# A change to a kernel

A Trainium2 kernel in Tile. Each change is traced through the code before it is run; then its result is given, and at the end why.

## The inputs

From the reference program:

~~~python
D_MODEL = 1024
BATCH = 1
SEQ = 1024
DEPTH = 2
N_MIXERS = 2
N_MLSTM_LAYERS = (DEPTH + N_MIXERS - 1) // N_MIXERS
N_ATTN_LAYERS = DEPTH // N_MIXERS
MLSTM_HEADS = 4
MLSTM_QK_DIM = D_MODEL // (2 * MLSTM_HEADS)
MLSTM_V_DIM = D_MODEL // MLSTM_HEADS
MLSTM_CHUNK = 128
MLSTM_N_GATES = 4 * MLSTM_HEADS
MLSTM_IN_WIDTH = 2 * MLSTM_HEADS * MLSTM_QK_DIM + 2 * D_MODEL + MLSTM_N_GATES
FGATE_BIAS_LO = 3.0
FGATE_BIAS_HI = 6.0
ATTN_HEAD_DIM = 64
ATTN_Q_HEADS = D_MODEL // ATTN_HEAD_DIM
ATTN_KV_HEADS = 4
ATTN_GROUP = ATTN_Q_HEADS // ATTN_KV_HEADS
WINDOW = 128
ATTN_BLOCK = 128
ATTN_IN_WIDTH = (ATTN_Q_HEADS + 2 * ATTN_KV_HEADS) * ATTN_HEAD_DIM
ROPE_THETA = 10000.0
D_FF = -(-(8 * D_MODEL) // (3 * 256)) * 256
EPS = 1e-6
kernel_name = "bidir_mlstm_swa_hybrid_trunk"
_drawn_inputs = setup_inputs
def setup_inputs(seed: int = 0) -> dict:
    key = jax.random.key(seed)
    ks = jax.random.split(key, 16)
    f32 = jnp.float32
    def w(k, shape, fan_in):
        return jax.random.normal(k, shape, f32) * (fan_in ** -0.5)
    x = jax.random.normal(ks[0], (BATCH, SEQ, D_MODEL), f32)
    positions = jnp.broadcast_to(jnp.arange(SEQ, dtype=jnp.int32), (BATCH, SEQ))
    norm_mix_w = 1.0 + 0.02 * jax.random.normal(ks[1], (DEPTH, D_MODEL), f32)
    norm_ffn_w = 1.0 + 0.02 * jax.random.normal(ks[2], (DEPTH, D_MODEL), f32)
    norm_final_w = 1.0 + 0.02 * jax.random.normal(ks[3], (D_MODEL,), f32)
    mlstm_w_in = w(ks[4], (N_MLSTM_LAYERS, D_MODEL, MLSTM_IN_WIDTH), D_MODEL)
    fbias = jnp.linspace(FGATE_BIAS_LO, FGATE_BIAS_HI, MLSTM_HEADS, dtype=f32)
    base = jnp.stack([jnp.zeros_like(fbias), fbias, jnp.zeros_like(fbias), fbias], axis=0)
    mlstm_b_gate = (base[None] + 0.1 * jax.random.normal(ks[5], (N_MLSTM_LAYERS, 4, MLSTM_HEADS), f32)
                    ).reshape(N_MLSTM_LAYERS, MLSTM_N_GATES)
    mlstm_norm_w = 1.0 + 0.02 * jax.random.normal(ks[6], (N_MLSTM_LAYERS, D_MODEL), f32)
    mlstm_w_out = w(ks[7], (N_MLSTM_LAYERS, D_MODEL, D_MODEL), D_MODEL)
    attn_w_in = w(ks[8], (N_ATTN_LAYERS, D_MODEL, ATTN_IN_WIDTH), D_MODEL)
    attn_sink = 0.5 * jax.random.normal(ks[9], (N_ATTN_LAYERS, ATTN_Q_HEADS), f32)
    attn_w_out = w(ks[10], (N_ATTN_LAYERS, ATTN_Q_HEADS * ATTN_HEAD_DIM, D_MODEL), ATTN_Q_HEADS * ATTN_HEAD_DIM)
    ffn_w_in = w(ks[11], (DEPTH, D_MODEL, 2 * D_FF), D_MODEL)
    ffn_w_out = w(ks[12], (DEPTH, D_FF, D_MODEL), D_FF)
    return {"x": x, "positions": positions, "norm_mix_w": norm_mix_w, "norm_ffn_w": norm_ffn_w,
            "norm_final_w": norm_final_w, "mlstm_w_in": mlstm_w_in, "mlstm_b_gate": mlstm_b_gate,
            "mlstm_norm_w": mlstm_norm_w, "mlstm_w_out": mlstm_w_out, "attn_w_in": attn_w_in,
            "attn_sink": attn_sink, "attn_w_out": attn_w_out, "ffn_w_in": ffn_w_in,
            "ffn_w_out": ffn_w_out}
def setup_inputs(seed=0):
    import zlib
    import numpy as np
    out = dict(_drawn_inputs(seed))
    spreads = {}
    factors = {'norm_ffn_w': 2.905,
     'norm_final_w': 8.987,
     'mlstm_norm_w': 4.691,
     'attn_sink': 64.0,
     'attn_w_in': 2.725,
     'attn_w_out': 2.731}
    for name, (base, spread) in spreads.items():
        noise = np.random.default_rng([zlib.crc32(name.encode()), seed]).standard_normal(out[name].shape)
        drawn = base * np.exp(spread * noise) if base else spread * noise
        out[name] = __import__('jax').numpy.asarray(drawn.astype(out[name].dtype))
    for name, factor in factors.items():
        out[name] = (out[name] * factor).astype(out[name].dtype)
    return out
~~~

## The kernel

This version passes the check below. Parts that the changes do not touch are left out, as marked.

~~~python
import math
from contextlib import ExitStack, contextmanager
from fractions import Fraction
import numpy as np
import concourse.bass as bass
import concourse.tile as tile
from concourse import mybir
from concourse._compat import with_exitstack
from concourse.masks import make_identity
F32 = mybir.dt.float32
F32R = mybir.dt.float32r
I32 = mybir.dt.int32
# ... lines 13 to 16 left out
P = 128
S = 1024
D = 1024
KT = D // P
HALF = 512
# ... lines 22 to 25 left out
DFF = 2816
NF = DFF // P
EPS = 1e-6
NEG = -3.0e38
SLAB = 2 * S
UNIT = 1032
N_UNITS = 46
FF_CHUNKS = ((0, 6), (6, 14), (14, 22))
# ... lines 34 to 38 left out
def _pieces(n, bits):
    rest = Fraction("6.28318530717958647692528676655900576839433879875021164194988918461563281257")
    out = []
    for _ in range(n):
# ... lines 43 to 56 left out
class Pair:
    def __init__(self, tiles):
        self.tiles = tiles
    def __getitem__(self, key):
        rows, cols = key
        a, b = cols.start or 0, cols.stop or SLAB
        i = a // S
        assert b <= (i + 1) * S, (a, b)
        return self.tiles[i][rows, a - i * S:b - i * S]
class Trunk:
    def __init__(self, ctx, tc, h):
        self.tc, self.nc, self.h = tc, tc.nc, h
        self.n = 0
        pool = lambda name, bufs: ctx.enter_context(tc.tile_pool(name=name, bufs=bufs))
        self.const = pool("const", 1)
        self.sl = pool("sl", N_UNITS)
        dram = ctx.enter_context(tc.tile_pool(name="keep", bufs=1, space=DRAM))
        self.ykeep = [dram.tile([P, SLAB], F32, name=f"ykeep{i}") for i in range(6)]
        self.hkeep = [[dram.tile([P, S], F32, name=f"hkeep{i}_{f}") for f in range(NF)] for i in range(2)]
        self.gkeep = dram.tile([4, NH, S], F32, name="gkeep")
        self.xkeep = dram.tile([P, KT, S], F32, name="xkeep")
        self.rkeep = dram.tile([4, 64, P], F32, name="rkeep")
        self.bounce = [dram.tile([4, 4, 32, S], F32, name=f"bounce{i}") for i in range(5)]
        self.pending = None
        self.cut_tiles = []
        self.tiles = self.feed(self.sources())
    def nm(self, s):
# ... lines 84 to 94 stand in the diff
    def slab(self, dtype=F32, name="slab"):
        return Pair([self.unit(dtype, name) for _ in range(2)])
    def t(self, shape, dtype, tag, bufs):
        return self.tmp.tile(shape, dtype, name=self.nm(tag), tag=tag, bufs=bufs)
    def t2(self, dtype=F32):
        return self.t([P, HALF], dtype, "t2", self.n_t2)
    def bank(self, tag):
        return self.ps.tile([P, HALF], F32, name=self.nm(tag), tag=tag, bufs=self.banks[tag])
    def setup(self):
        nc, c = self.nc, self.const
        self.nw = c.tile([P, 6, KT], F32, name="nw")
        nc.sync.dma_start(self.nw, self.h["norms"])
        next(self.tiles)
        self.ident = c.tile([P, P], F32, name="ident")
        make_identity(nc, self.ident)
        self.ones_r = c.tile([P, P], F32R, name="ones")
# ... lines 111 to 114 left out
    def sources(self):
# ... lines 116 to 123 left out
        for i in range(2):
            for f in range(NF):
                ffn[i] += cols(h["ffn_in"][i, f])
            for f0, f1 in FF_CHUNKS:
                ffn[i] += [h["ffn_out"][i, d, :, f0 * P:f1 * P] for d in range(KT)]
# ... lines 129 to 134 left out
    def feed(self, srcs):
        def load(i):
            if i >= len(srcs):
                return
            n = srcs[i].shape[-1]
            raw = self.unit(name="raw")[:, :n]
            self.nc.sync.dma_start(raw, srcs[i])
            ready.append((raw, n))
        ready = []
        load(0)
        yield
        for j in range(1, AHEAD):
            load(j)
        for i in range(len(srcs)):
            load(i + AHEAD)
            yield ready.pop(0)
    def cut(self, fast=False):
        nc = self.nc
        r, n = next(self.tiles)
        hi, lo = self.unit(F32R, "wh")[:, :n], self.unit(F32R, "wl")[:, :n]
# ... lines 155 to 160 left out
    def w(self, fast=False):
        return self.cut_tiles.pop() if self.cut_tiles else self.cut(fast=fast)
    def ahead(self):
        if not self.cut_tiles:
            self.cut_tiles.append(self.cut())
    def split(self, hi, lo, src, eng=None):
        self.nc.scalar.activation(hi, src, AF.Copy)
        (eng or self.nc.vector).tensor_tensor(lo, src, hi.bitcast(F32), op=ALU.subtract)
    def split_scaled(self, hi, lo, src, scale):
        self.nc.scalar.activation(hi, src, AF.Copy, scale=scale)
        self.nc.vector.scalar_tensor_tensor(
            lo, src, scale, hi.bitcast(F32), op0=ALU.mult, op1=ALU.subtract
        )
# ... lines 174 to 180 left out
    def product(self, pairs, done, n, rows=P, cols=HALF, bank="mm"):
        st = {}
        def part(i):
            if i == 0:
                p = pairs()
                st["ps"] = self.bank(bank)[:rows, :cols]
                st["jobs"] = three(p[:-1]) + three(p[-1:])
            jobs = st["jobs"]
            for j in range(len(jobs) * i // n, len(jobs) * (i + 1) // n):
                l, r = jobs[j]
                self.nc.tensor.matmul(st["ps"], lhsT=l, rhs=r, start=j == 0, stop=j == len(jobs) - 1)
            if i == n - 1:
                done(st["ps"])
        return [lambda i=i: part(i) for i in range(n)]
    def load_x(self, src):
        self.x = [self.unit(name="x") for _ in range(KT)]
        for half in range(2):
# ... lines 198 to 200 left out
    def keep_x(self, d):
        self.nc.scalar.dma_start(self.xkeep[:, d, :], self.x[d])
# ... lines 203 to 206 left out
    def norm_begin(self, which, kind="plain"):
        self.which = which
        self.seen = [0, 0]
        self.kind = kind
        self.R = self.const.tile([P, S], F32, name=self.nm("R"), tag="R", bufs=1)
        self.rcol = self.const.tile([P, NC], F32, name=self.nm("rcol"), tag="rcol", bufs=1)
        if kind == "plain":
            self.hn = [[None] * KT for _ in range(2)]
# ... lines 215 to 217 left out
        o = half * HALF
        return self.hn[0][k][:, o:o + HALF], self.hn[1][k][:, o:o + HALF]
    def norm_split(self, d, half):
        if half == 0:
            for i, name in enumerate(("hnh", "hnl")):
                self.hn[i][d] = self.unit(F32R, name)
        self.split_scaled(*self.hnv(d, half), self.xv(d, half), self.nw[:, self.which, d:d + 1])
    def norm_square(self, d, half):
        nc = self.nc
        x, acc = self.xv(d, half), self.Rv(half)
        n = self.seen[half]
        self.seen[half] += 1
        if n == 0:
            nc.scalar.activation(acc, x, AF.Square)
            return
        sq = self.t2()
# ... lines 234 to 239 stand in the diff
        a, b = (self.slab() for _ in range(2))
        for d in range(KT):
            x = self.xv(d, half)
            sq = (b if d % 2 else a)[:, d // 2 * HALF:(d // 2 + 1) * HALF]
            if half and d < 6:
                nc.scalar.activation(sq, x, AF.Square)
            else:
                G.tensor_tensor(sq, x, x, op=ALU.mult)
        V.tensor_tensor(a[:, :S], a[:, :S], b[:, :S], op=ALU.add)
        G.tensor_tensor(a[:, S:], a[:, S:], b[:, S:], op=ALU.add)
        yield
        V.tensor_tensor(a[:, :S], a[:, :S], a[:, S:], op=ALU.add)
        V.tensor_tensor(self.Rv(half), a[:, :HALF], a[:, HALF:S], op=ALU.add)
        yield
    def norm_add(self, d, half):
        if self.kind == "plain":
            self.norm_split(d, half)
        self.norm_square(d, half)
    def norm_forms(self, i):
        nc = self.nc
        V, A, G = nc.vector, nc.scalar, nc.gpsimd
        xa, xb = self.x[i], self.x[i + 4]
        wa, wb = (self.nw[:, self.which, d:d + 1] for d in (i, i + 4))
# ... lines 263 to 268 stand in the diff
        V.tensor_tensor(t12[:, lo_], ya[:, hi_], ya[:, lo_], op=ALU.subtract)
# ... lines 270 to 282 stand in the diff
            "t1": two(f12, lo_), "t2": two(f12, hi_), "t3": two(f34, lo_), "t4": two(f34, hi_),
        })
    def rsqrt(self, out, ss, n, tag, w):
        nc = self.nc
        v = self.t([P, w], F32, tag + "v", 2)
        g = self.t([P, w], F32, tag + "g", 2)
        nc.vector.tensor_scalar(v, ss, 1.0 / n, EPS, op0=ALU.mult, op1=ALU.add)
        nc.gpsimd.tensor_tensor(out, v, self.mhalf[:, :w], op=ALU.pow)
        for _ in range(2):
            nc.vector.scalar_tensor_tensor(g, out, -0.5, out, op0=ALU.mult, op1=ALU.mult)
            nc.vector.tensor_tensor(g, g, v, op=ALU.mult)
            nc.vector.scalar_tensor_tensor(out, g, 1.5, out, op0=ALU.add, op1=ALU.mult)
    def norm_sums(self, half):
        nc = self.nc
        pss = self.bank("mx")
        acc = self.Rv(half)
# ... lines 299 to 303 left out
    def spread(self, t, n):
        nc = self.nc
        hi, lo = (self.t2(F32R)[:, :n] for _ in range(2))
# ... lines 307 to 313 left out
        rb = self.bank("mx")[:, :n]
        nc.tensor.matmul(rb, lhsT=self.ones_r, rhs=hi, start=True, stop=False)
        nc.tensor.matmul(rb, lhsT=self.ones_r, rhs=lo, start=False, stop=True)
        nc.scalar.activation(self.R[:, t:t + n], rb, AF.Copy)
# ... lines 318 to 320 left out
    def last_add(self, d, t, n, po):
# ... lines 322 to 324 left out
        acc = self.R[:, t:t + n]
        if d == 0:
            nc.scalar.activation(acc, x, AF.Square)
            return
        sq = self.t2()[:, :n]
        nc.scalar.activation(sq, x, AF.Square)
        if d < KT - 1:
            nc.gpsimd.tensor_tensor(acc, acc, sq, op=ALU.add)
        else:
            self.sq = sq
    def last_sums(self, t, n):
        nc = self.nc
        pss = self.bank("mx")
        m, c = n // P, t // P
        for j in range(m):
            o = slice(t + j * P, t + (j + 1) * P)
            nc.tensor.matmul(pss[:, j:j + 1], lhsT=self.R[:, o], rhs=self.ones[:, 0:1], start=True, stop=False)
            nc.tensor.matmul(
                pss[:, j:j + 1], lhsT=self.sq[:, j * P:(j + 1) * P], rhs=self.ones[:, 0:1], start=False, stop=True
            )
        self.rsqrt(self.rcol[:, c:c + m], pss[:, :m], D, "n", m)
    def last_out(self, t, n):
# ... lines 347 to 349 left out
        o = [o] + [self.slab() for _ in range(KT // m - 1)]
        f = [o[k // m][:, k % m * n:(k % m + 1) * n] for k in range(KT)]
        w = [self.nw[:, self.which, k:k + 1] for k in range(KT)]
# ... lines 353 to 356 left out
        R = self.R[:, t:t + n]
        for k in range(KT):
            if k in late:
                nc.gpsimd.tensor_tensor(f[k], f[k], R, op=ALU.mult)
# ... lines 361 to 367 left out
    def settle(self):
        if self.pending:
            self.pending.pop(0)()
    def Rv(self, half):
        return self.R[:, half * HALF:(half + 1) * HALF]
    def dense_pairs(self, w, half, m=P):
        hi, lo = w
        return [((hi[:, k * m:(k + 1) * m], lo[:, k * m:(k + 1) * m]), self.hnv(k, half)) for k in range(KT)]
    def dense(self, w, half, m=P, bank="mm"):
        box = []
        for f in self.product(lambda: self.dense_pairs(w, half, m), box.append, 1, rows=m, bank=bank):
            f()
        return box[0]
    def v_parts(self, done):
        st = {}
        def part(c, j, n, i):
            if (c, j, i) == (0, 0, 0):
                st["w"] = [self.w(True), self.w(True)]
            half, o = c // 4, (c % 4) * P
            if j == 0 and i == 0:
                st[c] = self.bank("mm")[:, :DV]
            w = st["w"][j]
            pairs = []
            for k in range(4):
                x, e = self.hnv(4 * j + k, half), k * DV
                pairs.append(((x[0][:, o:o + P], x[1][:, o:o + P]), (w[0][:, e:e + DV], w[1][:, e:e + DV])))
            jobs = three(pairs)
            for a in range(len(jobs) * i // n, len(jobs) * (i + 1) // n):
                l, r = jobs[a]
                self.nc.tensor.matmul(
                    st[c], lhsT=l, rhs=r, start=j == 0 and a == 0, stop=j == 1 and a == len(jobs) - 1
                )
            if j == 1 and i == n - 1:
                done(c, st[c])
# ... lines 402 to 435 stand in the diff
            c = slice(k * P, (k + 1) * P)
            l, r = out[left], f[right]
            for a, b in ((0, 0), (0, 1), (1, 0)):
                self.nc.tensor.matmul(
# ... lines 440 to 507 stand in the diff
            if last:
                self.norm_begin(which, "final" if final else "plain")
            ahead = [] if last else list(range(*FF_CHUNKS[ci + 1]))
            def product(po, w, t, n):
                jobs = []
                for k in range(f1 - f0):
                    c = slice(k * P, (k + 1) * P)
                    jobs += three([((w[0][:, c], w[1][:, c]), tuple(h[:, t:t + n] for h in hs[f0 + k]))])
                for j, (l, r) in enumerate(jobs):
                    nc.tensor.matmul(po, lhsT=l, rhs=r, start=j == 0, stop=j == len(jobs) - 1)
            if last and final:
                ws = []
                parts = ((0, HALF), (HALF, 256), (HALF + 256, 256))
                for j, (t, n) in enumerate(parts):
                    for d in range(KT):
                        if j == 0:
                            ws.append(self.w())
                        po = self.bank("mm")[:, :n]
                        product(po, ws[d], t, n)
                        self.last_add(d, t, n, po)
                        if j and d == 0:
                            self.last_sums(*parts[j - 1])
                        if j and d == 2:
                            self.last_out(*parts[j - 1])
                self.last_sums(*parts[-1])
                self.last_out(*parts[-1])
                return
            for d in range(KT):
                w = self.w()
                for half in range(2):
                    po = self.bank("mm")
                    product(po, w, half * HALF, HALF)
                    if half == 0:
                        self.ahead()
                    x = self.xv(d, half)
                    V.tensor_tensor(x, x, po, op=ALU.add)
# ... lines 544 to 551 stand in the diff
    def out_pair(self, ys, last=False):
        nc = self.nc
        st = {}
        def piece(e, half):
            d = D_ORDER[e]
            def pairs():
                if e % 2 == 0 and half == 0:
                    st["w"] = self.w()
                if e % 2 == 1 and half == 0 and not (last and e == KT - 1):
                    self.ahead()
                w = st["w"]
                c = (e % 2) * HALF
                return [
                    (
                        (w[0][:, c + (2 * j + k) * P:c + (2 * j + k + 1) * P], w[1][:, c + (2 * j + k) * P:c + (2 * j + k + 1) * P]),
                        (y[half][:, k * HALF:(k + 1) * HALF], y[half][:, S + k * HALF:S + (k + 1) * HALF]),
                    )
                    for j, y in enumerate(ys) for k in range(2)
                ]
# ... lines 571 to 582 stand in the diff
        raw = self.slab()
        for j in range(2):
            self.nc.sync.dma_start(raw[:, j * S:(j + 1) * S], kept[:, j * S:(j + 1) * S])
        def halves():
            for half in range(2):
                t = self.slab(F32R)
                for j in range(2):
                    o = j * HALF
                    self.split(
                        t[:, o:o + HALF], t[:, S + o:S + o + HALF],
                        raw[:, j * S + half * HALF:j * S + (half + 1) * HALF], self.nc.vector if j else self.nc.gpsimd,
                    )
                y.append(t)
        return halves
    def gates(self):
        nc, h, c = self.nc, self.h, self.rows_pool
        V, A, T = nc.vector, nc.scalar, nc.tensor
        w = self.w()
        bg = c.tile([16, 1], F32, name="bg")
        A.dma_start(bg, h["bgate"])
        rows = self.rows_pool.tile([P, SLAB], F32R, name="rows")
        nc.gpsimd.memset(rows.bitcast(F32), 0.0)
        E = self.t2()[:, :P]
# ... lines 606 to 615 left out
        yield
        ps = []
        for half in range(2):
            ps.append(self.dense(w, half, 16, "pn"))
            yield
        for half in range(2):
            d = gr[:16, half * HALF:(half + 1) * HALF]
            V.tensor_tensor(d, ps[half], self.Rv(half)[:16], op=ALU.mult)
            V.tensor_scalar(d, d, bg, None, op0=ALU.add)
        A.dma_start(self.gkeep.rearrange("k h s -> (k h) s"), gr[:16, :S])
        tl = self.slab()
        gi = iter(range(16))
        tile_ = lambda: (lambda o: tl[:Q, o * P:(o + 1) * P])(next(gi))
        I, F, a, e, z, z2, p, b, M, it = (tile_() for _ in range(10))
        for dst, j in ((F, 2), (I, 0)):
            nc.sync.dma_start(dst, self.gkeep[j:j + 2].rearrange("d h (c l) -> (d h c) l", l=P))
        yield
        V.scalar_tensor_tensor(a, F, -1.0, F, op0=ALU.mult, op1=ALU.max)
        A.activation(e, a, AF.Exp, scale=-1.0)
        V.tensor_scalar(a, e, 2.0, None, op0=ALU.add)
        V.reciprocal(z2, a)
        V.tensor_tensor(z, e, z2, op=ALU.mult)
        V.tensor_tensor(z2, z, z, op=ALU.mult)
# ... lines 639 to 641 left out
        V.scalar_tensor_tensor(p, p, 1.0, z, op0=ALU.add, op1=ALU.mult)
        V.tensor_scalar(F, F, 0.0, None, op0=ALU.min)
# ... lines 644 to 660 left out
        V.tensor_tensor(am, bl, cl, op=ALU.add)
        yield
        pt = self.bank("mx")
# ... lines 664 to 677 left out
        yield
        pm = self.bank("mx")
        T.matmul(pm[:Q, 0:1], lhsT=row[:, 3 * Q:], rhs=self.ones[0:1, 0:1], start=True, stop=True)
        V.tensor_copy(mp, pm[:Q, 0:1])
        V.tensor_tensor(ml, mp, cl, op=ALU.max)
        V.tensor_scalar(nml, ml, -1.0, None, op0=ALU.mult)
        V.tensor_scalar(M, cm, mp, None, op0=ALU.max)
        rw = self.unit(F32R)[:Q, :4 * P].rearrange("p (j l) -> p j l", l=P)
        A.activation(rw[:, 0], M, AF.Copy, scale=-1.0)
        V.scalar_tensor_tensor(rw[:, 1], M, -1.0, rw[:, 0].bitcast(F32), op0=ALU.mult, op1=ALU.subtract)
        A.activation(it, M, AF.Exp, bias=mp, scale=-1.0)
        self.split(rw[:, 2], rw[:, 3], it)
        nc.sync.dma_start(self.rkeep.rearrange("j p l -> p j l"), rw.bitcast(F32))
        for j in range(2):
            for d in range(2):
                r0 = 64 * j + 32 * d
                (nc.sync if d else A).dma_start(
# ... lines 695 to 697 left out
        self.nM, self.it = rows[:, :S], rows[:, S:]
        A.activation(u[:, 1], u[:, 0], AF.Exp, bias=nml)
        V.tensor_tensor(e, b, M, op=ALU.add)
        A.activation(u[:, 2], e, AF.Exp, scale=-1.0)
        yield
        pc = self.bank("mx")
        for j in range(3):
            T.transpose(pc[:, j * Q:(j + 1) * Q], u[:, j], self.ident[:Q, :Q])
        self.col = c.tile([P, 3, Q], F32, name="col")
        V.tensor_copy(self.col.rearrange("p a b -> p (a b)"), pc[:, :3 * Q])
        sp = sm[:, 2:3]
        A.activation(sp, mp, AF.Exp, bias=nml)
        V.tensor_scalar(e[:, :Q], self.ident[:Q, :Q], sp, None, op0=ALU.mult)
        pd = self.bank("mx")
# ... lines 712 to 714 left out
    def cidx(self, c, d, hh):
        return 32 * d + hh * NC + c
    def m_in(self, hh, t):
        nc, h = self.nc, self.h
        V, A = nc.vector, nc.scalar
        st = {}
        def feature(unit, w, half):
            dst = lambda: t["qk" if unit == 0 else "so"][:, w * S + half * HALF:w * S + (half + 1) * HALF]
            def pairs():
                if w == 0 and half == 0:
                    t["qk" if unit == 0 else "so"] = self.slab()
                if half == 0:
                    st["w"] = self.w()
                else:
                    self.ahead()
                return self.dense_pairs(st["w"], half)
            def done(ps):
                if unit == 0 and w == 0:
                    V.scalar_tensor_tensor(
                        dst(), ps, 128.0 ** -0.5, self.Rv(half), op0=ALU.mult, op1=ALU.mult
                    )
                else:
                    V.tensor_tensor(dst(), ps, self.Rv(half), op=ALU.mult)
                if unit:
                    A.activation(dst(), dst(), AF.Sigmoid)
            return self.product(pairs, done, 8)
        def value(c, ps):
            if c == 0:
                t["vx"] = [[], []]
            if c % 4 == 0:
                for i, val in ((0, 1.0), (1, 0.0)):
                    vx = self.sl.tile([P, 4, VX], F32R, name=self.nm("vx"), tag="unit")
# ... lines 747 to 750 left out
            self.split_scaled(*vx, ps, self.rcol[:, c:c + 1])
        fs = sum((feature(u, w, half) for u in range(2) for w in range(2) for half in range(2)), [])
        return fs, self.v_parts(value)
    def m_mix(self, hh, st, keep):
        nc = self.nc
        V, A, G, T = nc.vector, nc.scalar, nc.gpsimd, nc.tensor
        y = []
        def scores(half):
            if half == 0:
                st["s"] = [self.slab(F32R) for _ in range(2)]
            pst = self.bank("mx")
# ... lines 762 to 768 left out
            for d in range(2):
                r = 32 * d + hh
                pm = self.bank("pk")
# ... lines 772 to 775 left out
                w = self.t2()
                for cc in range(4):
                    c = half * 4 + cc
                    A.activation(
                        w[:, cc * P:(cc + 1) * P], pm[:, cc * P:(cc + 1) * P], AF.Exp,
                        bias=self.col[:, 0, self.cidx(c, d, hh):self.cidx(c, d, hh) + 1],
# ... lines 782 to 784 left out
                G.affine_select(
# ... lines 786 to 791 left out
                self.split(t[:, o:o + HALF], t[:, S + o:S + o + HALF], w, G)
        def prep(d, j):
            half = j ^ d
            q, k = st["qk"].tiles
            r = 32 * d + hh
# ... lines 797 to 799 left out
            pi = self.bank("pn")
# ... lines 801 to 804 left out
            f = self.t2()
            V.tensor_tensor(f, q[:, half * HALF:(half + 1) * HALF], pi, op=ALU.mult)
            self.split(st["q"][:, o:o + HALF], st["q"][:, S + o:S + o + HALF], f, V)
            kt = k[:, half * HALF:(half + 1) * HALF]
            if j == 0:
                pk = self.bank("pk")
                for cc in range(4):
                    T.transpose(pk[:, cc * P:(cc + 1) * P], kt[:, cc * P:(cc + 1) * P], self.ident)
                A.activation(kt, pk, AF.Copy)
            f = self.t2()
            V.tensor_tensor(
                f.rearrange("p (c e) -> p c e", c=4), (kt if j else pk).rearrange("p (c e) -> p c e", c=4),
                self.col[:, 1, self.cidx(4 * half, d, hh):self.cidx(4 * half, d, hh) + 4].unsqueeze(2).broadcast_to([P, 4, P]), op=ALU.mult,
            )
            self.split(st["k"][:, o:o + HALF], st["k"][:, S + o:S + o + HALF], f, V)
        cp = [None, None]
        prev = [None, None]
        def part(t, d, cc):
            o = d * HALF + cc * P
            return t[:, o:o + P], t[:, S + o:S + o + P]
        def vxc(c):
            return tuple(st["vx"][i][c // 4][:, c % 4] for i in range(2))
        def state(s, d):
# ... lines 828 to 834 left out
            pk = self.bank("pk")
# ... lines 836 to 838 left out
            else:
                V.scalar_tensor_tensor(
                    cf, cf, self.sp[:, self.cidx(c, d, hh):self.cidx(c, d, hh) + 1], pk[:, :VX], op0=ALU.mult, op1=ALU.add
                )
            cp[d] = (self.t([P, VX], F32R, "cp", 6), self.t([P, VX], F32R, "cp", 6))
            self.split(*cp[d], cf, V)
        def step(s, d):
# ... lines 846 to 849 left out
            pn = self.bank("pn")
# ... lines 851 to 855 left out
            V.scalar_tensor_tensor(
                dn, pn[:, DV:DV + 1], -1.0, self.col[:, 2, self.cidx(c, d, hh):self.cidx(c, d, hh) + 1], op0=ALU.mult, op1=ALU.max
# ... lines 858 to 860 left out
            if s < 4:
                A.activation(hc, pn[:, :DV], AF.Copy, scale=dn)
            else:
# ... lines 864 to 867 left out
                A.activation(junk, hc, AF.Square, accum_out=st["ss"][:, c:c + 1])
# ... lines 869 to 871 left out
        def finish(half, dv):
# ... lines 873 to 880 left out
            pt = self.bank("pn")
# ... lines 882 to 884 left out
            f = self.t2()
            V.scalar_tensor_tensor(
                f, pt, self.nw[:, 5, 2 * hh + dv:2 * hh + dv + 1],
                so[:, dv * S + half * HALF:dv * S + (half + 1) * HALF], op0=ALU.mult, op1=ALU.mult,
            )
            if keep is None:
                o = dv * HALF
                self.split(y[half][:, o:o + HALF], y[half][:, S + o:S + o + HALF], f, G)
            else:
                nc.sync.dma_start(keep[:, dv * S + half * HALF:dv * S + (half + 1) * HALF], f)
# ... lines 895 to 905 left out
    def mlstm(self):
        nc, h = self.nc, self.h
        with ExitStack() as es:
            self.rows_pool = es.enter_context(self.tc.tile_pool(name="rows", bufs=1))
            es.enter_context(self.phase("m", 5, dict(mm=2, pn=2, pk=2, mx=2)))
# ... lines 911 to 913 left out
            next(gates)
            with self.tc.manual_schedule(engines={mybir.EngineType.Activation}):
                sums = [self.norm_direct(half) for half in range(2)]
                for half in range(2):
                    for d in range(KT):
                        self.norm_split(d, half)
                        if half and d == 4:
                            next(sums[0])
                    next(gates)
                    next(sums[half])
                next(sums[1])
            st = [{} for _ in range(NH)]
            ins = [self.m_in(hh, st[hh]) for hh in range(NH)]
            mix = [self.m_mix(hh, st[hh], self.ykeep[hh] if hh < NH - 1 else None) for hh in range(NH)]
            marks = (11, 16, 28, 36, 44)
            norms = [lambda: self.norm_sums(0), lambda: self.norm_rows(0), lambda: self.norm_sums(1), lambda: self.norm_rows(1)]
            for i, f in enumerate(ins[0][0]):
                if i in (1, 3, 4, 7):
                    norms.pop(0)()
                if i in marks:
                    next(gates, None)
# ... lines 935 to 937 left out
            for hh in range(NH):
                early, steps, late, y = mix[hh]
                if hh + 1 < NH:
                    weave(steps, ins[hh + 1][0])
                    nxt = mix[hh + 1][0]
                    both = [late[0], nxt[0], late[1], late[2], nxt[1], late[3], late[4], nxt[2], nxt[3]]
                    weave(both, ins[hh + 1][1])
                else:
                    backs = [self.take_back(self.ykeep[j], y01[j]) for j in range(2)]
                    self.load_x(h["x"])
                    back = lambda: self.take_back(self.ykeep[2], y2)()
                    idle = [lambda: None]
                    a, b = 4, 6
                    weave(steps[:a] + backs + steps[a:b])
                    weave(steps[b:] + [back] + late[:1] + 4 * idle + late[1:] + 4 * idle, self.out_pair(y01))
            self.norm_begin(1, "forms")
            weave(self.out_pair([y2, y], True))
            self.norm_end()
    def rope_tables(self):
        nc = self.nc
        V, A = nc.vector, nc.scalar
        self.cos, self.sin, ang, kh, r1, kl = (self.unit() for _ in range(6))
        invf = self.const.tile([P, 1], F32, name="invf")
        nc.sync.dma_start(invf, self.h["invf"])
# ... lines 962 to 990 stand in the diff
        st = {"late": []}
        def first(half, p1):
            t = st[half] = self.slab()
            a, b, c, d = (t[:, j * HALF:(j + 1) * HALF] for j in range(4))
            o = half * HALF
            V.tensor_tensor(a, p1, self.cos[:, o:o + HALF], op=ALU.mult)
            V.tensor_tensor(d, p1, self.sin[:, o:o + HALF], op=ALU.mult)
        def second(half, p2):
            t = st[half]
            a, b, c, d = (t[:, j * HALF:(j + 1) * HALF] for j in range(4))
            o = half * HALF
            V.tensor_tensor(b, p2, self.sin[:, o:o + HALF], op=ALU.mult)
            V.tensor_tensor(c, p2, self.cos[:, o:o + HALF], op=ALU.mult)
            G.tensor_tensor(a, a, b, op=ALU.subtract)
            G.tensor_tensor(c, c, d, op=ALU.add)
            sp = self.slab(F32R)
            for j, src in ((0, a), (1, c)):
                hi, lo = (sp[:, (j + i) * HALF:(j + i + 1) * HALF] for i in (0, 2))
                if scale is None:
                    self.split(hi, lo, src)
                else:
                    self.split_scaled(hi, lo, src, scale)
# ... lines 1013 to 1017 left out
        def dense(w, half):
            def pairs():
                if half == 0:
                    st["w"] = self.w()
                else:
                    self.ahead()
                if pre and w == 0 and half == 1:
                    self.settle()
                if pre and w == 1 and half == 0:
                    self.settle()
                    pre()
                    for i, p in enumerate(st["late"]):
                        first(i, p)
                return self.dense_pairs(st["w"], half)
            def done(ps):
                if w:
                    second(half, ps)
                elif pre:
                    st["late"].append(ps)
                else:
                    first(half, ps)
            return self.product(pairs, done, 12)
        return sum((dense(w, half) for w in range(2) for half in range(2)), [])
    def load_q(self, g):
        self.qst[g] = [self.slab(F32R) for _ in range(2)]
# ... lines 1043 to 1055 left out
    def attn_values(self):
        def value(c, ps):
            if c == 0:
                self.vt = [
                    [u.rearrange("p (c g a e) -> p c g a e", c=4, g=2, a=2) for u in self.slab(F32R).tiles]
                    for _ in range(2)
                ]
            for j in range(2):
                src = ps[:, j * P:(j + 1) * P].rearrange("p (g e) -> p g e", g=2)
                v = self.vt[j][c // 4]
                self.split_scaled(v[:, c % 4, :, 0], v[:, c % 4, :, 1], src, self.rcol[:, c:c + 1])
# ... lines 1067 to 1071 left out
    def attn_soft(self, g, b, st):
        nc = self.nc
        V, A, G, T = nc.vector, nc.scalar, nc.gpsimd, nc.tensor
# ... lines 1075 to 1077 left out
        def head(hd):
# ... lines 1079 to 1081 left out
            e, (mx, dn, ek) = st["e"], st["m"]
            qst, kk = self.qst[g], self.ks[g]
            ps = self.bank("sc")
            lq = qst[hd // 2][:, (hd % 2) * S + b * P:(hd % 2) * S + (b + 1) * P]
            for j in range(2):
                T.matmul(
                    ps[:, :n], lhsT=lq, rhs=kk[:, j * S + k0 * P:j * S + (k0 + nk) * P],
# ... lines 1089 to 1091 left out
            V.tensor_tensor_reduce(
                out=e[:, hd, :n], in0=ps[:, :n], in1=self.mask[:, m0:m0 + n], scale=1.0, scalar=self.nsink[:, s],
                op0=ALU.add, op1=ALU.min, accum_out=mx[:, c],
            )
            A.activation(e[:, hd, :n], e[:, hd, :n], AF.Exp, bias=mx[:, c], scale=-1.0, accum_out=dn[:, c])
            A.activation(ek[:, c], mx[:, c], AF.Exp, bias=self.sink[:, s])
        def scale(j):
            e, (mx, dn, ek) = st["e"], st["m"]
# ... lines 1100 to 1102 left out
            G.tensor_tensor(
# ... lines 1104 to 1106 left out
    def attn_tr(self, g, b, st):
        k0, nk = self.band(b)
        def block(t):
            pt = self.bank("tp")
            for i, hd in enumerate((0, 2, 1, 3)):
                self.nc.tensor.transpose(pt[:, i * P:(i + 1) * P], st["e"][:, hd, t * P:(t + 1) * P], self.ident)
            hi, lo = self.t2(F32R), self.t2(F32R)
            self.split(hi, lo, pt)
            st.setdefault("p", []).append((hi, lo))
        return [lambda t=t: block(t) for t in range(nk)]
    def attn_pv(self, g, b, st):
        nc = self.nc
        V, A, G = nc.vector, nc.scalar, nc.gpsimd
# ... lines 1120 to 1122 left out
        po = self.bank("mx")
# ... lines 1124 to 1127 left out
        t = self.R[:64, :HALF]
        A.activation(t, po[64:128], AF.Copy)
        o = self.R[:, HALF + b % 2 * 256:HALF + b % 2 * 256 + 256]
# ... lines 1131 to 1139 left out
        else:
# ... lines 1141 to 1144 left out
            self.split(*yy, o2, G)
    def attn_setup(self):
        nc = self.nc
        V, G = nc.vector, nc.gpsimd
        mask = self.mask = self.const.tile([P, 3 * P], F32, name="mask")
        G.memset(mask, 0.0)
        G.affine_select(
# ... lines 1152 to 1154 left out
        G.affine_select(
# ... lines 1156 to 1162 left out
    def attn(self):
# ... lines 1164 to 1169 left out
        with self.phase("a", 6, dict(mm=3, sc=2, tp=2, mx=1)):
# ... lines 1171 to 1179 left out
            st = [{} for _ in units]
# ... lines 1181 to 1185 left out
            for i in range(n + 3):
# ... lines 1187 to 1195 left out
                    j = i + 1 - NQ
                    backs.append(self.take_back(self.ykeep[3 + j], y01[j]))
                if i == NQ:
                    for f in backs:
                        f()
                    self.load_x(self.xkeep)
                if i < NQ:
                    k = len(qs) * (i + 1) // NQ
                    fill, nq = qs[nq:k], k
                else:
                    k = max(0, len(outs) * (i - NQ) // (n + 2 - NQ))
                    fill, no = outs[no:k], k
                weave([lambda m=m: [f() for f in m] for m in main], fill)
            self.norm_begin(3, "forms")
            weave(self.out_pair(self.y23, True))
            self.norm_end()
# ... lines 1212 to 1223 stand in the diff
def trunk(ctx: ExitStack, tc: tile.TileContext, h):
    Trunk(ctx, tc, h).run()
def _pack(w):
    k, n = w.shape[0] // P, w.shape[1]
    return w.reshape(k, P, n).transpose(1, 0, 2).reshape(P, k * n)
def _two(a, b):
    return np.concatenate([_pack(a), _pack(b)], axis=1)
def _pack_out(wo):
    w = wo.reshape(2, 4, P, KT, P)[:, :, :, list(D_ORDER)].reshape(2, 4, P, 2, 4, P).transpose(0, 3, 2, 4, 1, 5)
    return np.ascontiguousarray(w).reshape(4, P, 2 * D)
def arrange(inp):
    g = lambda n: np.asarray(inp[n])
    out = {}
    out["x"] = np.ascontiguousarray(g("x")[0].T.reshape(KT, P, S).transpose(1, 0, 2))
    out["pos"] = np.ascontiguousarray(g("positions").reshape(1, S))
    j = np.arange(P) % 32
# ... lines 1240 to 1253 left out
    for hh in range(NH):
        units.append(_two(w[:, hh * P:(hh + 1) * P], w[:, 512 + hh * P:512 + (hh + 1) * P]))
        o = 2048 + hh * DV
        units.append(_two(w[:, o:o + P], w[:, o + P:o + DV]))
        wv = w[:, 1024 + hh * DV:1024 + (hh + 1) * DV]
# ... lines 1259 to 1272 left out
    out["ffn_in"] = np.ascontiguousarray(
        fi.reshape(2, KT, P, 2, NF, P).transpose(0, 4, 2, 3, 1, 5)
    ).reshape(2, NF, P, 2 * D)
    out["ffn_out"] = np.ascontiguousarray(
        fo.reshape(2, NF, P, KT, P).transpose(0, 3, 2, 1, 4)
    ).reshape(2, KT, P, NF * P)
    return out
def kernel(**inputs):
# ... lines 1281 to 1289 left out
    h["out"] = nc.dram_tensor("out_0_dram", (P, KT, S), F32, kind="ExternalOutput").ap()
# ... lines 1291 to 1294 left out
    return np.ascontiguousarray(o.transpose(1, 0, 2).reshape(D, S).T).reshape(1, S, D)
~~~

## The check

Each version is built for the chip and then run in the instruction-level simulator with its race detector on. The run must end, and the outputs must be finite and agree with the reference within bounds. A version can fail by a data race, a semaphore race, a deadlock, NaN or inf, wrong values, a read of memory that it has not written, or a refusal by the build. The simulator fills memory that was never written with NaN and refuses most reads of bytes that still belong to an earlier tile. Tile gives a tile its slot at its first write; tiles of one tag take their slots in the order in which the code first writes them, while other ready work may be reordered; a deadlock over slots is found when the kernel is built. The race detector takes semaphore waits and drains, with what follows from them, as order. Queue order serves between TensorE's matmuls and transposes, except in the row-tile case below; on another engine it does not order a compute instruction's write after an earlier compute instruction's read, whatever the distance. It also counts as data races, when nothing orders them, two engines on one PSUM bank and 32-partition quadrant, reads included; two matmuls from different row tiles of one tiling mode into one bank and quadrant; and two Pool instructions in which different Q7 cores both read or both write the same 16 partitions, the cores being counted from each operand's start partition. A wait on an engine's compute instruction covers its earlier compute instructions. Most reads of SBUF or PSUM bytes last written under another tensor's name are refused, padding included.

## Change 1, to the kernel above

~~~diff
--- before.py
+++ after.py
@@ -84,11 +84,11 @@
         self.n += 1
         return f"{s}_{self.n}"
     @contextmanager
-    def phase(self, name, n_t2, banks):
+    def phase(self, name, n_t2, banks, spare=False):
         tc = self.tc
         with tc.tile_pool(name=name, bufs=2) as tmp:
             with tc.tile_pool(name=name + "p", bufs=2, space=PSUM) as ps:
-                self.tmp, self.n_t2, self.ps, self.banks = tmp, n_t2, ps, banks
+                self.tmp, self.n_t2, self.ps, self.banks, self.spare = tmp, n_t2, ps, banks, spare
                 yield
     def unit(self, dtype=F32, name="slab"):
         return self.sl.tile([P, UNIT], dtype, name=self.nm(name), tag="unit")[:, :S]
@@ -234,6 +234,15 @@
         nc.scalar.activation(sq, x, AF.Square)
         eng = nc.vector if n == KT - 1 else nc.gpsimd
         eng.tensor_tensor(acc, acc, sq, op=ALU.add)
+    def norm_square_row(self, d):
+        nc = self.nc
+        if not self.seen[0]:
+            nc.scalar.activation(self.R, self.x[d], AF.Square)
+        else:
+            sq = self.unit(name="sq")
+            nc.scalar.activation(sq, self.x[d], AF.Square)
+            nc.vector.tensor_tensor(self.R, self.R, sq, op=ALU.add)
+        self.seen = [n + 1 for n in self.seen]
     def norm_direct(self, half):
         nc = self.nc
         V, G = nc.vector, nc.gpsimd
@@ -263,6 +272,10 @@
         lo_, hi_ = slice(0, HALF), slice(HALF, S)
         f1 = self.unit(F32R, "f1")
         self.split_scaled(f1[:, lo_], f1[:, hi_], xa[:, lo_], wa)
+        pair = lambda n: (self.unit(F32R, n + "h"), self.unit(F32R, n + "l"))
+        f23 = pair("f23")
+        self.split_scaled(*f23, xb, wb)
+        f12 = pair("f12")
         ya = self.unit(name="ya")
         A.activation(ya, xa, AF.Copy, scale=wa)
         t12, t34 = self.unit(name="t12"), self.unit(name="t34")
@@ -270,13 +283,9 @@
         V.scalar_tensor_tensor(t12[:, hi_], xb[:, hi_], wb, t12[:, lo_], op0=ALU.mult, op1=ALU.subtract)
         V.scalar_tensor_tensor(t34[:, lo_], xb[:, hi_], wb, ya[:, hi_], op0=ALU.mult, op1=ALU.subtract)
         V.scalar_tensor_tensor(t34[:, hi_], xb[:, lo_], wb, t12[:, hi_], op0=ALU.mult, op1=ALU.subtract)
-        pair = lambda n: (self.unit(F32R, n + "h"), self.unit(F32R, n + "l"))
-        f12 = pair("f12")
-        self.split(*f12, t12, G)
-        f23 = pair("f23")
-        self.split_scaled(*f23, xb, wb)
+        self.split(*f12, t12)
         f34 = pair("f34")
-        self.split(*f34, t34, G)
+        self.split(*f34, t34)
         two = lambda f, c: (f[0][:, c], f[1][:, c])
         self.forms.append({
             "b11": (f1[:, lo_], f1[:, hi_]), "b21": two(f23, lo_), "b22": two(f23, hi_),
@@ -402,34 +411,35 @@
         order = [(0, 0), (1, 0), (0, 1), (1, 1)] + [(c, j) for c in range(2, NC) for j in range(2)]
         return [lambda c=c, j=j, i=i: part(c, j, 2, i) for c, j in order for i in range(2)]
     def left(self):
-        V, G = self.nc.vector, self.nc.gpsimd
+        V = self.nc.vector
         g, u = next(self.tiles)[0], next(self.tiles)[0]
         lo_, hi_ = slice(0, HALF), slice(HALF, S)
         a11, a12, a21, a22 = g[:, lo_], g[:, hi_], u[:, lo_], u[:, hi_]
-        s12, s34 = (self.t([P, S], F32, "s", 3) for _ in range(2))
+        wide = (lambda: self.t([P, S], F32, "s", 3)) if self.spare else (lambda: self.unit(name="s"))
+        s12, s34 = wide(), wide()
         pair = lambda n: (self.unit(F32R, n + "h"), self.unit(F32R, n + "l"))
         two = lambda f, c: (f[0][:, c], f[1][:, c])
         out = {}
         def one():
             wa = pair("wa")
-            self.split(*wa, g, G)
+            self.split(*wa, g)
             out["a11"], out["a12"] = two(wa, lo_), two(wa, hi_)
             V.tensor_tensor(s12[:, lo_], a21, a22, op=ALU.add)
             V.tensor_tensor(s12[:, hi_], s12[:, lo_], a11, op=ALU.subtract)
         def two_():
-            wb = pair("wb")
-            self.split(*wb, s12, G)
-            out["s1"], out["s2"] = two(wb, lo_), two(wb, hi_)
             V.tensor_tensor(s34[:, lo_], a11, a21, op=ALU.subtract)
             V.tensor_tensor(s34[:, hi_], a12, s12[:, hi_], op=ALU.subtract)
+            wc = pair("wc")
+            self.split(*wc, s34)
+            out["s3"], out["s4"] = two(wc, lo_), two(wc, hi_)
         def three_():
-            wc = pair("wc")
-            self.split(*wc, s34, G)
-            out["s3"], out["s4"] = two(wc, lo_), two(wc, hi_)
+            wb = pair("wb")
+            self.split(*wb, s12)
+            out["s1"], out["s2"] = two(wb, lo_), two(wb, hi_)
         def four():
             wd = self.unit(F32R, "wd")
             out["a22"] = (wd[:, lo_], wd[:, hi_])
-            self.split(*out["a22"], a22, G)
+            self.split(*out["a22"], a22)
         return out, [one, two_, three_, four]
     def seven(self, out, ps, left, right, start=True, stop=True):
         for k, f in enumerate(self.forms):
@@ -440,68 +450,72 @@
                     ps, lhsT=l[a][:, c], rhs=r[b], start=start and k + a + b == 0,
                     stop=stop and k == 3 and a == 1, skip_group_check=True,
                 )
-    def ffn_up(self, i, between=None):
+    def ffn_up(self, i):
         nc = self.nc
         V, A, G = nc.vector, nc.scalar, nc.gpsimd
-        cur, todo = self.left()
-        for f in todo:
-            f()
+        cur, self.first = self.first, None
+        self.hs = {}
         for f in range(NF):
-            if f == 1 and between:
-                between()
-            nxt, todo = self.left() if f + 1 < NF else (None, [])
+            if f + 1 < NF:
+                nxt, todo = self.left()
+            else:
+                nxt, todo = None, [lambda k=k: self.hidden(i, k) for k in range(FF_CHUNKS[0][1] - 2)]
             more = lambda: todo.pop(0)() if todo else None
             hs = self.unit(name="hs")
             R0, R1 = self.Rv(0), self.Rv(1)
-            pa, pb = self.bank("mm"), self.bank("mm")
+            pa = self.bank("mm")
             self.seven(cur, pa, "a11", "b11")
             p1 = self.t2()
             A.activation(p1, pa, AF.Copy)
+            pe = self.bank("mm")
+            self.seven(cur, pe, "s4", "b22")
+            more()
+            self.seven(cur, pa, "a12", "b21", start=False)
+            pb = self.bank("mm")
+            self.seven(cur, pb, "s2", "t2")
             self.settle()
-            self.seven(cur, pb, "s2", "t2")
             u2 = self.t2()
             V.tensor_tensor(u2, pb, p1, op=ALU.add)
-            more()
-            self.seven(cur, pa, "a12", "b21", start=False)
+            pc = self.bank("mm")
+            self.seven(cur, pc, "s1", "t1")
             self.settle()
+            V.tensor_tensor(u2, pc, u2, op=ALU.add)
             g0 = self.t2()
             V.tensor_tensor(g0, pa, R0, op=ALU.mult)
             A.activation(g0, g0, AF.Silu)
             G.tensor_tensor(g0, g0, R0, op=ALU.mult)
+            V.tensor_tensor(u2, pe, u2, op=ALU.add)
+            V.tensor_tensor(u2, u2, R1, op=ALU.mult)
+            A.activation(u2, u2, AF.Silu)
+            G.tensor_tensor(u2, u2, R1, op=ALU.mult)
             more()
             self.seven(cur, pb, "s3", "t3", start=False)
             u3 = self.t2()
             V.tensor_tensor(u3, pb, p1, op=ALU.add)
-            pc = self.bank("mm")
-            self.seven(cur, pc, "s1", "t1")
-            more()
             c22 = self.t2()
             V.tensor_tensor(c22, pc, u3, op=ALU.add)
+            V.tensor_tensor(hs[:, HALF:], u2, c22, op=ALU.mult)
+            more()
             pd = self.bank("mm")
             self.seven(cur, pd, "a22", "t4")
             V.tensor_tensor(u3, pd, u3, op=ALU.add)
             V.tensor_tensor(hs[:, :HALF], g0, u3, op=ALU.mult)
             more()
-            self.seven(cur, pc, "s4", "b22", start=False)
-            V.tensor_tensor(u2, pc, u2, op=ALU.add)
-            V.tensor_tensor(u2, u2, R1, op=ALU.mult)
-            A.activation(u2, u2, AF.Silu)
-            G.tensor_tensor(u2, u2, R1, op=ALU.mult)
-            V.tensor_tensor(hs[:, HALF:], u2, c22, op=ALU.mult)
             nc.scalar.dma_start(self.hkeep[i][f], hs)
             cur = nxt
-    def ffn_down(self, i, which, final=False, spill=None):
-        nc = self.nc
-        V, G = nc.vector, nc.gpsimd
-        def load(f):
-            raw = self.unit(name="hraw")
-            nc.sync.dma_start(raw, self.hkeep[i][f])
-            hl = self.unit(F32R, "hh"), self.unit(F32R, "hl")
-            self.split(*hl, raw, V if f % 2 else G)
-            return hl
-        hs = {}
-        for f in range(*FF_CHUNKS[0]):
-            hs[f] = load(f)
+    def hidden(self, i, f):
+        raw = self.unit(name="hraw")
+        self.nc.sync.dma_start(raw, self.hkeep[i][f])
+        self.hs[f] = self.unit(F32R, "hh"), self.unit(F32R, "hl")
+        self.split(*self.hs[f], raw)
+    def ffn_down(self, i, which, final=False, spill=None, side=()):
+        nc = self.nc
+        V = nc.vector
+        side = iter(side)
+        hs = self.hs
+        for f in range(len(hs), FF_CHUNKS[0][1]):
+            self.hidden(i, f)
+        self.ahead()
         self.load_x(self.xkeep)
         for ci, (f0, f1) in enumerate(FF_CHUNKS):
             last = ci == len(FF_CHUNKS) - 1
@@ -544,8 +558,10 @@
                     if last:
                         self.norm_add(d, half)
                 if ahead:
-                    n = ahead.pop(0)
-                    hs[n] = load(n)
+                    self.hidden(i, ahead.pop(0))
+                if ci < 2:
+                    for _ in range(3):
+                        next(side, None)
                 if last and spill is not None:
                     self.keep_x(d)
         self.norm_end()
@@ -571,12 +587,16 @@
             def done(po):
                 x = self.xv(d, half)
                 nc.vector.tensor_tensor(x, x, po, op=ALU.add)
-                if last:
-                    self.norm_add(d, half)
-                    if e % 2 and half:
-                        self.norm_forms(e // 2)
-                        self.keep_x(e // 2)
-                        self.keep_x(e // 2 + 4)
+                if last and e % 2 and half:
+                    i = e // 2
+                    if i == 3:
+                        self.first, todo = self.left()
+                        for f in todo:
+                            f()
+                    self.norm_forms(i)
+                    for k in (i, i + 4):
+                        self.norm_square_row(k)
+                        self.keep_x(k)
             return self.product(pairs, done, 6)
         return sum((piece(e, half) for e in range(KT) for half in range(2)), [])
     def take_back(self, kept, y):
@@ -962,29 +982,45 @@
         pi = r1.bitcast(I32)
         nc.sync.dma_start(pi, self.h["pos"].broadcast_to([P, S]))
         V.tensor_copy(kl, pi)
+        yield
         V.tensor_scalar(ang, kl, invf, None, op0=ALU.mult)
+        yield
         V.tensor_scalar(kh, ang, 1.0 / (TWO_PI * 4096.0), MAGIC, op0=ALU.mult, op1=ALU.add)
+        yield
         V.tensor_scalar(kh, kh, -MAGIC, 4096.0, op0=ALU.add, op1=ALU.mult)
+        yield
         q = _pieces(9, 7)
         V.scalar_tensor_tensor(r1, kh, -q[0], ang, op0=ALU.mult, op1=ALU.add)
+        yield
         for x in q[1:4]:
             V.scalar_tensor_tensor(r1, kh, -x, r1, op0=ALU.mult, op1=ALU.add)
+            yield
         V.tensor_scalar(kl, r1, 1.0 / TWO_PI, MAGIC, op0=ALU.mult, op1=ALU.add)
+        yield
         V.tensor_scalar(kl, kl, -MAGIC, None, op0=ALU.add)
+        yield
         seq = [(kh, q[0]), (kh, q[1])]
         for j in range(7):
             seq += [(kh, q[j + 2]), (kl, q[j])]
         r = ang
         for kk, x in seq:
             V.scalar_tensor_tensor(r, kk, -x, r, op0=ALU.mult, op1=ALU.add)
+            yield
         lim = 3.1415925
         V.tensor_scalar(kl, r, lim, -lim, op0=ALU.min, op1=ALU.max)
+        yield
         A.activation(self.sin, kl, AF.Sin)
+        yield
         V.tensor_scalar(r1, r, 1.5707963267948966, None, op0=ALU.add)
+        yield
         V.tensor_scalar(kh, r1, 3.141592653589793, -TWO_PI, op0=ALU.is_gt, op1=ALU.mult)
+        yield
         V.tensor_tensor(r1, r1, kh, op=ALU.add)
+        yield
         V.tensor_scalar(r1, r1, lim, -lim, op0=ALU.min, op1=ALU.max)
+        yield
         A.activation(self.cos, r1, AF.Sin)
+        yield
     def rope_in(self, u, scale, pre=None):
         nc = self.nc
         V, G = nc.vector, nc.gpsimd
@@ -1212,12 +1248,12 @@
     def run(self):
         self.setup()
         self.mlstm()
-        with self.phase("f0", 9, dict(mm=6, mx=2)):
+        with self.phase("f0", 9, dict(mm=6, mx=2), True):
             self.attn_setup()
-            self.ffn_up(0, between=self.rope_tables)
-            self.ffn_down(0, 2, spill=self.xkeep)
+            self.ffn_up(0)
+            self.ffn_down(0, 2, spill=self.xkeep, side=self.rope_tables())
         self.attn()
-        with self.phase("f1", 9, dict(mm=6, mx=2)):
+        with self.phase("f1", 9, dict(mm=6, mx=2), True):
             self.ffn_up(1)
             self.ffn_down(1, 4, final=True)
 @with_exitstack
~~~

### Trace

1. Hunks in order.
 - `phase` gains `spare`, stored as `self.spare`.
 - `norm_square_row(d)` is new: it squares `x[d]` over [P,1024] into `self.R`, or into a `unit` tile `sq` that VectorE adds.
 - `norm_forms`: f23 moves before `ya`, f12's handles are made earlier, and the splits move from Pool to Vector.
 - `left`: s12/s34 come from tag "s" (spare) or "unit"; wc is now split before wb.
 - `ffn_up`: starts from `self.first`; a fifth bank `pe` holds s4·b22; `hidden` runs in the last trip.
 - `ffn_down`: takes `self.hs`, calls `ahead()` early and steps `side`.
 - `out_pair`: calls `left()` at i == 3, then forms, row squares and keeps.
 - `rope_tables` becomes a generator; `run` passes it as `side`.

2. `phase`. Phases "m" and "a" use the default False; f0 and f1 pass True as the fourth positional argument, which is `spare`. The attribute is set before any `left()`. Closed.

3. `norm_square_row`. `norm_begin` sets `seen = [0, 0]`. The first call, d=0, takes the branch `activation(self.R, self.x[d], AF.Square)`, which writes all 1024 columns. The next call, d=4, makes `sq` and adds. Calls run (i, i+4) for i = 0..3: eight squares, `seen` ends [8, 8]. R's old readers (mixer evacuations, or attn_pv's scratch) precede `norm_begin`'s new R tile, whose slot waits for them. Are the x values complete? The pair i is handled at `e % 2 and half`, after all four additions, provided D_ORDER is 0,4,1,5,...; its definition is not printed, but the passing code already called `norm_forms(e // 2)` there, which reads x[i] and x[i+4]. `keep_x` follows and reads only.

4. `norm_forms`. `split_scaled(*f23, xb, wb)` needs only xb and wb, both complete. f12's handles take slots only at their first write, after t12's last write. `self.split(*f12, t12)` runs on Vector: both inputs are SBUF tensors at partition 0, so no cross-quadrant pair arises, and the output is F32R in SBUF. The dictionary entries are unchanged.

5. `left`. `one` writes s12 low as a21+a22 and high as minus a11, as before. `two_` writes s34 from a11, a21, a12 and s12 high, then splits wc. `three_` splits s12, which nobody has altered since. Keys s1/s2 map to wb and s3/s4 to wc, as before. V is defined; G is no longer named there.

6. Source order for `self.first`. In `out_pair(last)`, `self.w()` is called at e = 0,2,4,6 and `ahead()` at e = 1,3,5 only. At (e=7, half 1) `cut_tiles` is empty, so `next(self.tiles)` returns ffn_in[i,0]'s two columns. `ffn_up` then takes f+1 for f = 0..20: 22 pairs in all. `self.first` tiles must survive the phase exit: with spare False, s12/s34 and all outputs are in `self.sl`, which outlives phases. In `attn`, likewise.

7. Algebra of one `ffn_up` trip. pa: a11·b11 with start, copied to p1, then a12·b21 with start=False. Its bits stay set, because no other first matmul touches that bank while pa holds it. pb: s2·t2, u2 = pb+p1, then += s3·t3, u3 = pb+p1. pc: s1·t1 only; u2 += pc. pe: s4·b22; u2 += pe. Formerly pc took s4·b22 on top, so u2 is the same sum. c22 = pc+u3 is formed before `u3 = pd + u3`. Could c22 now include s4·b22 by mistake? No, that product is in pe. Each Vector instruction has one PSUM input.

8. R in the first trip. `self.settle()` occurs twice, after pb's and pc's matmuls, both before `g0 = pa * R0` and before u2 uses R1. The printed attention path also settles exactly twice before its use, so two pending entries is consistent. norm_end's own lines are left out.

9. PSUM slots. mm=6, mx=2 is eight banks. Per trip: pa, pe, pb, pc, pd. The seventh allocation (next pe) waits for the first pa, freed by g0's read, which needs none of the later banks. t2: p1, u2, g0, u3, c22, plus hi/lo of the two spreads in trip 0: nine in all at nine slots, and the first to be reused wait on work already issued.

10. `more()` is called four times per trip: after pe, after the u2 chain, after hs high, at the end. `left` gives four pieces, so nxt is complete. Last trip, f = 21: `FF_CHUNKS[0][1] - 2` = 4, hidden k = 0..3. They read hkeep[i][0..3], written at trips 0..3; the DRAM tiles are tracked. `ffn_down` then does `range(4, 6)`. Chunk 0 reads hs[0..5]: present. The `ahead` list fills 6..13 and 14..21.

11. `ahead()` before `load_x`: the queue's next source is ffn_out[i,0] chunk 0, and d=0's `self.w()` pops that one. In the final branch `ws.append(self.w())` first pops the tile cut at ci=1, d=7. Order holds.

12. Unit slots, 46. Let A be AHEAD (not printed), counting tiles that must stay until something later is allocated.
 - Forms at i=3: 28 forms + 7 of `first` + x3, x7 + t34 = 38, plus A raws. y's eight are freed by matmuls already issued.
 - `ffn_up` steady: 28 + 7 nxt + g, u + A = 37 + A; cur's users need no later unit. Formerly cos and sin sat here too, so this is looser.
 - `ffn_down` ci=0, cutting w7: hs 12, loaded 12, x 8, rope 6, raws A+1, hi/lo 2 = 41 + A.
 - ci=1, cutting w7: 16 + 12 + 8 + cos/sin 2 + A + 3 = 41 + A, a demand the old code already met. So the four rope temporaries in ci=0 reach no new peak.

13. Rope steps. Yields: 1+1+1+1+1+3+1+1+16+7 = 33. Three per d over ci 0 and 1 gives 48 calls, so cos is written by ci=1, d=2, before `attn`. Everything before the first yield, including the six units and invf, runs at ci=0, d=0. Is a temporary freed only by later units? `kl` and `r1` are last read by the writes of `self.sin` and `self.cos`, which are units themselves; with step 12's counts a cycle is unlikely. `side=()` in layer 1 gives None each time.

14. Names: `ffn_down` drops G; its printed body uses none. `between` has no remaining caller. `self.hs` is reset each layer.

15. Weighing. No certain fault was found. The riskiest new demand is `self.first` held with the forms across the phase exit; `self.sl`'s 46 slots against 38 + A closes it. Unprinted AHEAD and norm_end leave some doubt. The forecast is a pass, with a slot deadlock as the remaining risk.

Verdict before the run: it passes the check (chance of passing: 83 in 100).

### Result

The version passed the check. It also gave the right result on a Trainium2 chip.

## Why change 1 passed

A near version read memory that it had not written, or went out of bounds:

~~~text
RuntimeError: Attempt to read data for sbuf tensor slab_1436_8292 (id: 1047) accessed memory that's potentially conflicting with
  - wh_1609_9589 (line 94, id: 1180)
~~~

From that version to this one:

~~~diff
--- before.py
+++ after.py
@@ -561,5 +561,5 @@
                     self.hidden(i, ahead.pop(0))
                 if ci < 2:
-                    for _ in range(2):
+                    for _ in range(3):
                         next(side, None)
                 if last and spill is not None:
~~~

The result rests on a count in the code. `rope_tables` now runs only when `next(side, None)` steps it. It has 33 yields: 5, then 3 from `q[1:4]`, 2, 16 from `seq`, and 7. The write `A.activation(self.cos, r1, AF.Sin)` sits between the 32nd and 33rd, so it needs 33 calls.

`if ci < 2` covers two chunks of `KT` = 8 passes. `range(3)` gives 48 calls, and the cosine write falls at ci=1, d=2, before `self.attn()`. In the near version `range(2)` gives 32 calls, so everything up to the last clamp of `r1` is issued and the write of `self.cos` never is. `next(side, None)` hides the shortfall, since nothing demands that the generator finish.

`tables` in `attn`, which `rope_in` calls as `pre()` ahead of `first`, then reads `self.cos` as an operand. The near message refuses a read of `slab_1436_8292` in memory that may conflict with `wh_1609_9589`. `slab` is the default name of `unit()`, which makes `self.cos`, and `wh` is a weight tile from `cut` under the same tag "unit". The message does not name `self.cos`; it is the likely tile, being the one whose first write was lost. The deciding rule, that most reads of SBUF or PSUM bytes last written under another tensor's name are refused, is the checker's.

The trace in hindsight. The forecast was right. Step 13 decided it: 33 yields against 48 calls, with the cosine write at ci=1, d=2, all confirmed on recount. One count is false: step 12 holds six rope units in ci=0, but a tile takes its slot at its first write, and `self.sin` and `self.cos` are first written at calls 28 and 33, in ci=1. Only `ang`, `kh`, `r1` and `kl` are held there, so the sum is 39 + A, not 41 + A, and the finding of no new peak stands. The forecast's ranking put the held `self.first` tiles first and did not note that 16 passes at two calls each would fall one short. Steps 6, 8 and 12 leaned on left-out lines: the rest of `sources`, the length of `pending`, and `AHEAD`. The clean build settles the slot doubt, and the pass in the simulator and on the chip shows that R was ready in the first trip.

To carry over. When straight-line setup becomes a generator stepped with `next(side, None)` inside another loop, count its yields up to the last write and compare them with the calls made before the first reader, because a shortfall is silent in the code.
